# A change to a kernel

A Trainium2 kernel in raw Bass. Each change is traced through the code before it is run; then its result is given, and at the end why.

## The inputs

From the reference program:

~~~python
D_MODEL = 1024
BATCH = 1
SEQ = 256
DEPTH = 2
POOL_WINDOWS = (2, 4, 8, 16)
POOL_GROUP = 128
POOL_WIDTH = POOL_GROUP * len(POOL_WINDOWS)
ATTN_HEADS = 8
HEAD_DIM = 64
ATTN_WIDTH = ATTN_HEADS * HEAD_DIM
MOBA_BLOCK = 256
MOBA_TOPK = 3
Q_CHUNK = 64
RNN_BLOCKS = 10
RNN_BLOCK = 128
RNN_WIDTH = RNN_BLOCKS * RNN_BLOCK
RNN_CONV = 4
RG_C = 8.0
D_FF = 2816
FFN_CONV = 3
EPS = 1e-6
NEG_INF = -1e30
N_EVEN = (DEPTH + 1) // 2
N_ODD = DEPTH // 2
N_MIXERS = 2
N_SSD_LAYERS = (DEPTH + N_MIXERS - 1) // N_MIXERS
N_MLA_LAYERS = DEPTH // N_MIXERS
N_SUBLAYERS = 3
FFN_RES_WEIGHT = 0.5
NORM_EPS = 1e-6
SSD_EXPAND = 2
D_INNER = SSD_EXPAND * D_MODEL
SSD_HEAD_DIM = 64
SSD_HEADS = D_INNER // SSD_HEAD_DIM
SSD_GROUPS = 8
SSD_HEADS_PER_GROUP = SSD_HEADS // SSD_GROUPS
SSD_STATE = 128
SSD_CONV = 5
SSD_CHUNK = 128
SSD_CONV_CH = D_INNER + 2 * SSD_GROUPS * SSD_STATE
SSD_IN = D_INNER + SSD_CONV_CH + 2 * SSD_HEADS
SSD_NORM_GROUP = D_INNER // SSD_GROUPS
MLA_HEADS = 16
def setup_inputs(seed=0):
    out = dict(first_inputs(seed))
    for name, value in second_inputs(seed + 1).items():
        if name != "x":
            out[name + "_2"] = value
    return out
def setup_inputs(seed=0):
    import zlib
    import numpy as np
    out = dict(_drawn_inputs(seed))
    spreads = {}
    factors = {'pa_q_gain': 4.872,
     'pa_k_gain': 5.288,
     'rg_conv_b': 2.82,
     'rg_b_a': 8.0,
     'rg_b_x': 8.0,
     'ffn_conv_b': 4.939,
     'ssd_conv_b_2': 7.462,
     'ssd_d_2': 8.0,
     'ssd_norm_g_2': 3.054,
     'mla_q_norm_g_2': 8.0,
     'mla_kv_norm_g_2': 7.453,
     'mla_q_head_g_2': 8.0,
     'mla_k_head_g_2': 8.0}
    for name, (base, spread) in spreads.items():
        noise = np.random.default_rng([zlib.crc32(name.encode()), seed]).standard_normal(out[name].shape)
        drawn = base * np.exp(spread * noise) if base else spread * noise
        out[name] = jnp.asarray(drawn.astype(out[name].dtype))
    for name, factor in factors.items():
        out[name] = (out[name] * factor).astype(out[name].dtype)
    return out
~~~

## The kernel

This version passes the check below. Parts that the changes do not touch are left out, as marked.

~~~python
from contextlib import ExitStack
import numpy as np
import concourse.bass as bass
from concourse import mybir
F32 = mybir.dt.float32
F32R = mybir.dt.float32r
I32 = mybir.dt.int32
BF16 = mybir.dt.bfloat16
ALU = mybir.AluOpType
ACT = mybir.ActivationFunctionType
AX = mybir.AxisListType
P = 128
T = 256
D = 1024
KD = D // P
# ... lines 16 to 23 left out
SSD_H, SSD_G = 32, 8
# ... lines 25 to 33 left out
STAGES = [("pa_in", 8), ("pa_out", 4), ("f0_up", 22), ("f0_down", 11),
# ... lines 35 to 39 left out
N0, _n = {}, 0
for _name, _s in STAGES:
    N0[_name] = _n
    _n += _s
NSLABS = _n
SLABS = dict(STAGES)
# ... lines 46 to 52 left out
RESID, SUMS, HID, _h = {}, {}, {}, 0
# ... lines 54 to 108 left out
        last = [first + s + 2 for s in range(3 if name == "ssd_out" else 0, slabs - 3)] if name.endswith(("down", "out")) else \
# ... lines 110 to 118 left out
SPLITS, HALVED = [], []
# ... lines 120 to 143 left out
def build(nc, x, slabs, par, con, tab, small, cvec, pos, wmod, out):
    with ExitStack() as ctx:
# ... lines 146 to 159 left out
        HHL = sb("HHL", [P, 2, KF, T], F32R)
        HH, HL = HHL[:, 0], HHL[:, 1]
        A1 = sb("A1", [P, 16, T])
        a2_at = (nc.sbuf_base + 31) // 32 * 32
        A2 = sb("A2", [P, 16, T])
        S = sb("S", [P, 4096])
# ... lines 166 to 215 left out
        psum = ctx.enter_context(nc.psum_tensor("psum", [P, 8, 512], F32))
        bank = [psum[:, b, :] for b in range(8)]
        names = """par_loaded con_loaded ident_loaded slab_begun second_begun late_loaded hi_ready lo_ready slab_used even_evacuated odd_evacuated
# ... lines 219 to 226 left out
            col_turn cols_ready cb_ready expo_ready decay_made mt_ready y_ready yz_ready
            ysq_ready ysq_folded ysum_ready ysum_kept yroot_ready ydiag_ready yspread_ready yn_ready
            yh_ready lat_kept lat_sum lat_root lat_hi lat_row pe_scaled rope_summed
# ... lines 230 to 237 left out
        def col(name, k=0, i=None, step=0):
            if name == "nmix0":
                return CN[:, CON["first_gain"] + k:CON["first_gain"] + k + 1]
            at = COL[name] + k
            return PAR[:, at:at + 1] if i is None else PAR[:, bass.ds(i * step + at, 1)]
# ... lines 243 to 245 left out
            return CN[:, CON[name]:CON[name] + w]
        ident, ones = con_mat("ident"), con_mat("ones")
        def head_window(i):
            at = CON["head_rows"] + 2 - 2 * (i // 4)
            return CN[:, at:at + 32]
        def up_count(name, s):
            return evacuated[s % 2], (EV0, OD0)[s % 2][name] + s // 2 + 1
# ... lines 253 to 258 stand in the diff
        def _(sp):
            front = CON["pair64"]
            sp.dma_start(CN[:, 0:front], con[:, 0:front]).then_inc(q["ident_loaded"], 16)
            for k in range(4):
                sp.dma_start(X[:, 2 * k:2 * k + 2, :], x[:, 2 * k:2 * k + 2, :]).then_inc(x_loaded[k], 16)
            sp.dma_start(raw[:, 0, 0:HALF], slabs[0][:, 0:HALF]).then_inc(q["slab_begun"], 16)
            sp.dma_start(raw[:, 0, HALF:], slabs[0][:, HALF:]).then_inc(raw_loaded[0], 16)
            sp.dma_start(raw[:, 1, 0:HALF], slabs[1][:, 0:HALF]).then_inc(q["second_begun"], 16)
# ... lines 267 to 269 left out
            def load(k, n):
                if n - RAW in FIRST:
                    sp.wait_ge(q["slab_used"], n - RAW + 1)
                else:
                    sp.wait_ge(q["lo_ready"], 2 * (SPLITS[n - RAW] + 1))
# ... lines 275 to 293 left out
        def _(pe):
            mm = nc.tensor.matmul
            norms = [0]
            def three(dst, n, j, xh, xl, start):
                k = SPLITS[n] % SPLIT
                wh, wl = hi[:, k, j * P:(j + 1) * P], lo[:, k, j * P:(j + 1) * P]
                mm(dst, wh, xh, start=start, stop=False, skip_group_check=True)
                mm(dst, wh, xl, start=False, stop=False, skip_group_check=True)
                return mm(dst, wl, xh, start=False, stop=False, skip_group_check=True)
            def up_slab(stage, s, i=None):
# ... lines 304 to 308 left out
                for m in range(2):
                    pe.wait_ge(q["lo_ready"], plus(2 * SPLITS[n] + m + 1, i, 8))
# ... lines 311 to 313 left out
                last.then_inc(q["slab_used"], 1)
# ... lines 315 to 319 left out
            def ssd_slab(s):
# ... lines 321 to 323 left out
                for m in range(1 if SSD_KINDS[s] == "D" else 2):
                    pe.wait_ge(q["lo_ready"], 2 * SPLITS[n] + (2 if SSD_KINDS[s] == "D" else m + 1))
# ... lines 326 to 328 left out
                last.then_inc(q["slab_used"], 1)
            def raw_slab(stage, dst, wide=T, bank_of_sums=3):
# ... lines 331 to 349 left out
                def spread():
                    pe.wait_ge(q["diag_ready"], k + 1)
                    mm(bank[4][:, 0:T], ones, R[:, 0:T], start=True, stop=True).then_inc(q["spread_ready"], 1)
# ... lines 353 to 370 left out
                last.then_inc(q["slab_used"], 1)
            def paced_slab(n, preps, high, low, order=range(KD), steps=range(KD + 1)):
                k = SPLITS[n] % SPLIT
                pe.wait_ge(q["lo_ready"], 2 * SPLITS[n] + 2)
# ... lines 375 to 388 left out
                if KD in steps:
                    last.then_inc(q["slab_used"], 1)
            def paced_up(n, preps, order=range(KD), shift=0, steps=range(KD + 1)):
                b = bank[(n + shift) % 4]
                paced_slab(n, preps,
                           lambda m, half, w, x_, first: mm(b[:, m * T:(m + 1) * T], w, x_,
                                                            start=(first and m == 0 and half == 0), stop=False,
                                                            skip_group_check=True),
                           lambda m, w, x_: mm(b[:, m * T:(m + 1) * T], w, x_, start=False, stop=False,
                                               skip_group_check=True), order, steps)
            def wide(n, s, m, kt, start):
# ... lines 400 to 403 left out
                return mm(dst[:, T:2 * T], lo[:, k, j * P:(j + 1) * P], XHL[:, kt, 0, :], start=False, stop=False,
                          skip_group_check=True)
            def gated_slab(stage, s, i=None):
# ... lines 407 to 410 left out
                for m in range(2):
                    pe.wait_ge(q["lo_ready"], plus(2 * SPLITS[n] + m + 1, i, 8))
                    for kt in range(KD):
                        last = wide(n, s, m, kt, kt == 0)
                last.then_inc(q["slab_used"], 1)
            def both_sums(m, n, j, xhl, start):
# ... lines 417 to 419 left out
                return mm(bank[m][:, 0:T], lo[:, k, j * P:(j + 1) * P], xhl[:, 0, :], start=False, stop=False,
                          skip_group_check=True)
            def ffn_down(stage, up, freed_by):
                n, last_slab = N0[stage], SLABS[stage] - 1
                pe.wait_ge(q["h_ready"], HID[stage] + 1)
                pe.wait_ge(q["lo_ready"], 2 * SPLITS[n] + 2)
# ... lines 426 to 429 left out
                last.then_inc(q["slab_used"], 1)
                with pe.Fori(0, 2) as i:
                    for s in range(1, 5):
                        n = N0[stage] + s
                        pe.wait_ge(q["h_ready"], plus(HID[stage] + s + 1, i, 4))
                        for kk in range(2):
                            pe.wait_ge(q["lo_ready"], plus(2 * SPLITS[n] + kk + 1, i, 8))
# ... lines 437 to 439 left out
                        last.then_inc(q["slab_used"], 1)
                assert last_slab == 10
                for s in (9, 10):
                    n = N0[stage] + s
                    pe.wait_ge(q["h_ready"], HID[stage] + s + 1)
                    pe.wait_ge(q["lo_ready"], 2 * SPLITS[n] + 2)
# ... lines 446 to 456 left out
                    last.then_inc(q["slab_used"], 1)
            def gated_stage(stage, preps, bank_of_sums=3):
                raw_slab(stage, lambda m: psum[:, m, 0:T + 2], T + 2, bank_of_sums)
                paced_slab(N0[stage] + 1, preps,
                           lambda m, half, w, x_, first: mm(psum[:, 2 + m, half:half + T], w, x_,
                                                            start=(first and half == 0), stop=False,
                                                            skip_group_check=True),
                           lambda m, w, x_: mm(psum[:, 2 + m, T:2 * T], w, x_, start=False, stop=False,
                                               skip_group_check=True))
# ... lines 466 to 474 left out
            def up_stage(stage, preps, bank_of_sums=3):
# ... lines 476 to 481 left out
                loops = SLABS[stage] // 4 - 1
                with pe.Fori(0, loops) as i:
                    for s in range(4, 8):
                        up_slab(stage, s, i)
                for s in range(4 + 4 * loops, SLABS[stage]):
                    up_slab(stage, s)
            def down_slab(stage, s, i=None):
                n = N0[stage] + s
                pe.wait_ge(q["h_ready"], plus(HID[stage] + s + 1, i, 4))
                for kk in range(2):
                    pe.wait_ge(q["lo_ready"], plus(2 * SPLITS[n] + kk + 1, i, 8))
                    for m in range(KD):
                        if i is None:
                            xh, xl = HH[:, 2 * s + kk, :], HL[:, 2 * s + kk, :]
                        else:
                            xh = HH[:, bass.ds(i * 8 + 2 * s + kk, 1), :].rearrange("p a t -> p (a t)")
                            xl = HL[:, bass.ds(i * 8 + 2 * s + kk, 1), :].rearrange("p a t -> p (a t)")
# ... lines 499 to 507 stand in the diff
                if loops:
# ... lines 509 to 515 stand in the diff
                s = SLABS[stage] - 1
                n = N0[stage] + s
                pe.wait_ge(q["h_ready"], HID[stage] + s + 1)
                pe.wait_ge(q["lo_ready"], 2 * SPLITS[n] + 2)
                for m in range(KD):
                    for kk in range(2):
                        last = three(bank[4 + m // 2][:, m % 2 * T:(m % 2 + 1) * T], n, kk * KD + m,
                                     HH[:, 2 * s + kk, :], HL[:, 2 * s + kk, :], start=False)
                    if m % 2 and m < KD - 1:
                        last.then_inc(q["pair_summed"], 1)
                last.then_inc(q["slab_used"], 1)
# ... lines 527 to 529 left out
            def attention(done, heads, query, key, value, banks, freed, preps, before, ready, ahead, distances=None):
# ... lines 531 to 533 left out
                def scores(*some):
# ... lines 535 to 540 left out
                    for j in range(2):
                        seen = keys_seen(j)
                        for h in some:
                            last = mm(bank[banks[h % depth]][:, j * T:j * T + seen], query(h, j), key(h)[:, 0:seen],
                                      start=(j == 0 and distances is None), stop=(j == 1), skip_group_check=True)
# ... lines 546 to 594 left out
            def qk_spread(s):
                pe.wait_ge(q["qk_factor"], 1)
                for t in range(2):
                    for r in range(2):
                        i = 2 * PAIRS[s] + t
                        at = 32 * (i % 4) + 2 * (i // 4) + r
                        last = mm(bank[PAIR_BANKS[s]][r * 64:r * 64 + 64, t * T:(t + 1) * T],
                                  ident[:, at:at + 1].to_broadcast([P, 64]), QKF, start=(t == 0), stop=(t == 1),
                                  skip_group_check=True)
# ... lines 604 to 620 left out
            def pool_mix(h):
# ... lines 622 to 624 left out
                if h == 6:
                    pe.wait_ge(q["pooled"], 1)
                    pe.wait_ge(q["late_loaded"], 16 * 4)
                    for g in range(4):
                        last = mm(bank[6 + g // 2][:, g % 2 * T:(g % 2 + 1) * T], SW[:, g, :],
                                  UP[:, 0, g, PAD:PAD + T], start=(g % 2 == 0), stop=(g % 2 == 1),
                                  skip_group_check=True)
# ... lines 632 to 643 left out
            for n in (6, 7):
                for i in range(4):
                    if i % 2 == 0:
                        pe.wait_ge(q["lo_ready"], 2 * SPLITS[n] + i // 2 + 1)
# ... lines 648 to 665 left out
                last.then_inc(q["slab_used"], 1)
# ... lines 667 to 673 left out
            def gates(u):
                pe.wait_ge(*up_count("rg_in", u))
                for t in (2 * u, 2 * u + 1):
# ... lines 677 to 679 left out
                    mm(bank[4 + t % 4][:, 0:T], SW[:, 4 + t, :], S[:, at:at + T], start=True, stop=False,
                       skip_group_check=True)
                    mm(bank[4 + t % 4][:, T:2 * T], SW[:, 14 + t, :], S[:, at:at + T], start=False,
                       stop=True, skip_group_check=True).then_inc(q["ri_ready"], 1)
            raw_slab("rg_in", lambda m: bank[N0["rg_in"] % 4][:, m * T:(m + 1) * T])
            for s in range(1, RNN):
# ... lines 686 to 693 left out
                else:
                    for m in range(2):
                        pe.wait_ge(q["lo_ready"], 2 * SPLITS[n] + m + 1)
# ... lines 697 to 699 left out
                    last.then_inc(q["slab_used"], 1)
# ... lines 701 to 722 left out
            def expo(h):
                if h >= 2:
                    pe.wait_ge(q["decay_made"], h - 1)
                b = 4 + 2 * (h % 2)
                for d in range(2):
# ... lines 728 to 731 left out
                    mm(both, identr[:, :], mask, start=False, stop=False,
                       skip_group_check=True).then_inc(q["expo_ready"], 1)
            def cb(g):
                if g >= 2:
                    pe.wait_ge(q["mt_ready"], 4 * (g - 1))
                for j in range(2):
                    last = mm(bank[g % 2][:, j * T:(j + 1) * T], A2[:, g, j * P:(j + 1) * P], A2[:, 8 + g, :],
                              start=(j == 0), stop=(j == 1), skip_group_check=True)
# ... lines 740 to 760 left out
            def group_sums(g):
                pe.wait_ge(q["ysq_folded"], g + 1)
                to = group_bank(g)
                for j in range(2):
                    at = g % 2 * 512 + j * P
                    last = mm(to[:, j:j + 1], S[:, at:at + P], ones[:, 0:1],
                              start=(j == 0), stop=(j == 1), skip_group_check=True)
                last.then_inc(q["ysum_ready"], 1)
            def spread(g):
# ... lines 770 to 776 stand in the diff
                else:
                    pe.wait_ge(q["yz_ready"], pair - 1)
                if pair % 2 == 0 and pair >= 4:
                    group_sums((pair - 4) // 2)
                pe.wait_ge(q["mt_ready"], 2 * pair + 2)
                for j in range(2):
                    for row in (0, 64):
                        last = mm(bank[2 + pair % 2][row:row + 64, 0:T], XST[:, pair, j, row:row + 64],
# ... lines 785 to 790 stand in the diff
                if pair == 0:
                    pe.wait_ge(*ssd_count(23))
                if pair % 2 == 0 and pair < 14:
# ... lines 794 to 805 stand in the diff
                    for g in range(2, 6):
                        spread(g)
                    group_sums(SSD_G - 2)
                    group_sums(SSD_G - 1)
                if s == 3:
# ... lines 811 to 818 stand in the diff
            paced_up(N0["mla_in"] + 1, 10)
            pe.wait_ge(q["row_kept"], norms[0])
            up_slab("mla_in", 2)
            def latent_sums():
                pe.wait_ge(q["lat_kept"], 3)
                pe.wait_ge(q["x_ready"], 82)
                for c, tiles in ((0, (0, 1, 2)), (2, (3, 4))):
                    for j in range(2):
                        for k in tiles:
                            mm(bank[1][:, c + j:c + j + 1], S[:, (k + 4) * T + j * P:(k + 4) * T + (j + 1) * P],
                               ones[:, 0:1], start=(c == 0 and j == 0 and k == 0), stop=False,
                               skip_group_check=True)
                pe.wait_ge(q["x_ready"], 88)
                pe.wait_ge(q["pe_scaled"], 1)
                for k in (7, 8):
                    mm(bank[3][:, 0:T], ones, S[:, k * T:(k + 1) * T], start=(k == 7), stop=False,
                       skip_group_check=True)
                mm(bank[3][:, T:2 * T], CN[64:96, CON["ones"]:CON["ones"] + P], S[64:96, 9 * T:10 * T],
                   start=False, stop=True, skip_group_check=True).then_inc(q["lat_sum"], 1)
            def rope():
                pe.wait_ge(q["lat_root"], 1)
                pe.wait_ge(q["lat_row"], 1)
                mm(bank[3][:, 0:T], con_mat("rope_sum"), A1[:, 5, :], start=True,
                   stop=True).then_inc(q["rope_summed"], 1)
            def mq_sums(k):
# ... lines 844 to 846 left out
                for g in range(4):
                    at = CON["q_rows"] + 3 + g % 2 * 4 - k
                    last = mm(bank[7][32 * g:32 * g + 4, 0:T], CN[:, at:at + 4], S[:, g * T:(g + 1) * T],
                              start=(k == 0), stop=(k == 3), skip_group_check=True)
                last.then_inc(q["mq_sum"], 2)
            def mq_columns():
                pe.wait_ge(q["mq_rows"], 1)
                heads = ident.rearrange("p (g c) -> p c g", g=4)[:, 0:4, :]
                for j in range(2):
                    last = mm(bank[7][:, T + 16 * j:T + 16 * (j + 1)].rearrange("p (c g) -> p c g", c=4),
                              QSUM[:, j * P:(j + 1) * P], heads, start=(j == 0), stop=(j == 1),
                              skip_group_check=True)
                last.then_inc(q["mq_cols"], 1)
            query_banks = [(4, 5), (6, 0), (1, 2), (4, 5)]
            for s in range(4):
# ... lines 862 to 871 left out
                for m in range(4):
                    if m % 2 == 0:
                        pe.wait_ge(q["lo_ready"], 2 * SPLITS[n] + m // 2 + 1)
# ... lines 875 to 879 left out
                last.then_inc(q["slab_used"], 1)
# ... lines 881 to 888 left out
            for m in range(8):
                if m % 4 == 0:
                    pe.wait_ge(q["lo_ready"], 2 * SPLITS[n] + m // 4 + 1)
# ... lines 892 to 897 left out
                if m % 2:
                    last.then_inc(q["mk_made"] if m < 7 else q["slab_used"], 1)
# ... lines 900 to 910 left out
            def values(r):
                half, j = r // 2, r % 2
                if r == 0:
                    pe.wait_ge(q["lo_ready"], 2 * SPLITS[n] + 2)
# ... lines 915 to 924 left out
                last.then_inc(q["mv_made"] if r < 3 else q["slab_used"], 1)
# ... lines 926 to 954 left out
            def out_tiles(s, m, *kts):
                n = N0["mla_out"] + s
                pe.wait_ge(q["lo_ready"], 2 * SPLITS[n] + m + 1)
# ... lines 958 to 993 left out
            last.then_inc(q["slab_used"], 1)
            out_tiles(1, 0, 4, 5, 6, 7)
            out_tiles(1, 1, *range(KD)).then_inc(q["slab_used"], 1)
# ... lines 997 to 1001 left out
        def _(act):
            f = nc.scalar.activation
            def split_hi(n, i=None, ahead=False):
# ... lines 1005 to 1013 left out
                if k >= SPLIT:
                    act.wait_ge(q["slab_used"], plus(HALVED[k - SPLIT] + 1, i, 4))
                for h in range(2):
# ... lines 1017 to 1019 left out
                    f(hi[:, k % SPLIT, at], raw[:, n % RAW, at], ACT.Copy).then_inc(q["hi_ready"], 1)
            def down_stage(stage, between={}):
                loops = SLABS[stage] // 4 if SLABS[stage] > 8 and not between else 0
                if loops:
                    with act.Fori(0, loops) as i:
                        for s in range(4):
                            split_hi(N0[stage] + s + 2, i)
                for s in range(4 * loops, SLABS[stage] - 1):
                    split_hi(N0[stage] + s + 2)
                    if s in between:
                        between[s]()
            norms = [0]
            def norm(stage, gain=None, layer=0, shift=None, bank_of_sums=3, then=None):
# ... lines 1033 to 1041 left out
                def scaled(kt):
                    if shift is None:
                        f(XG[:, kt, :], X[:, kt, :], ACT.Copy, scale=col(gain, kt)).then_inc(q["xg_ready"], 1)
# ... lines 1045 to 1071 left out
                for kt in range(KD):
# ... lines 1073 to 1075 left out
                    if shift is None:
                        f(XH[:, kt, :], S[:, kt * T:(kt + 1) * T], ACT.Copy).then_inc(q["xh_ready"], 1)
# ... lines 1078 to 1080 left out
                f(R[:, T:2 * T], bank[4][:, 0:T], ACT.Copy).then_inc(q["row_kept"], 1)
# ... lines 1082 to 1089 left out
            def shifts_kept(b, done=None):
                f(tiny[:, 200:202].rearrange("p (a t) -> p a t", t=1), psum[:, b:b + 2, T:T + 1],
                  ACT.Copy).then_inc(q["shift_kept"] if done is None else done, 1)
# ... lines 1093 to 1101 left out
            def conv_ffn(stage, layer):
                def pair(p, i=None):
                    b = p % 2
                    for side in range(2):
# ... lines 1106 to 1111 left out
                        else:
                            act.wait_ge(q["slab_used"], plus(n + 1, i, 4))
                        if side == 0 and p >= 2:
                            act.wait_ge(q["h_ready"], plus(HID[DOWN[stage]] + p - 1, i, 2))
# ... lines 1116 to 1132 left out
            def gated_ffn(stage):
                first = 11 * GATED.index(stage)
                def high(p):
                    act.wait_ge(q["hidden_made"], first + p + 1)
                    buf = S[:, 3072 + p % 2 * 512:3584 + p % 2 * 512]
                    f(HH[:, 2 * p:2 * p + 2, :], buf.rearrange("p (a t) -> p a t", a=2),
                      ACT.Copy).then_inc(q["hh_made"], 1)
                def keep_half(s):
                    act.wait_ge(q["slab_used"], N0[stage] + s + 1)
# ... lines 1142 to 1148 left out
                    f(S[:, 1024 + s % 2 * 512:1536 + s % 2 * 512].rearrange("p (a t) -> p a t", a=2),
                      psum[:, b:b + 2, T:2 * T], ACT.Copy).then_inc(q["half_kept"], 1)
# ... lines 1151 to 1169 left out
            def attention(done, heads, scale, scores, first, also, begun=None, first_keys=T):
# ... lines 1171 to 1181 left out
                def keep_pair(p):
                    act.wait_ge(q["head_ready"], done + 2 * p + 2)
                    f(XH[:, first + p, :], bank[4 + p % 2][:, 0:T], ACT.Copy).then_inc(q["cat_hi"], 1)
# ... lines 1185 to 1188 left out
                for h in range(heads):
# ... lines 1190 to 1196 left out
                    f(S[:, at:at + kept], bank[2 + h % 2][:, 0:kept], ACT.Copy).then_inc(q["turned_ready"], 1)
# ... lines 1198 to 1205 left out
            for s in range(8):
# ... lines 1207 to 1209 left out
                if s:
                    act.wait_ge(q["slab_used"], s + 1)
# ... lines 1212 to 1215 left out
                if s < 4:
                    f(S[:, s * 512:(s + 1) * 512], b[:, :], ACT.Square).then_inc(q["qk_kept"], 1)
                    f(A1[:, 2 * s:2 * s + 2, :], b[:, :].rearrange("p (a t) -> p a t", a=2), ACT.Copy,
                      scale=col("q_gain" if s < 2 else "k_gain")).then_inc(evacuated[s % 2], 1)
                elif s < 6:
                    if s == 4:
                        act.wait_ge(q["pool_steps"], 1)
                    f(UP[:, 0, 2 * s - 8:2 * s - 6, PAD:PAD + T],
                      b[:, :].rearrange("p (a t) -> p a t", a=2), ACT.Copy).then_inc(evacuated[s % 2], 1)
# ... lines 1225 to 1233 left out
            def pool_tiles(h):
                if h == 6:
                    act.wait_ge(q["pool_mixed"], 1)
                    for g in range(4):
                        f(XH[:, g, :], bank[6 + g // 2][:, g % 2 * T:(g % 2 + 1) * T], ACT.Copy,
                          scale=col("pool_scale", g)).then_inc(q["cat_hi"], 1)
# ... lines 1240 to 1245 left out
            def softplus_1():
# ... lines 1247 to 1249 left out
                f(tiny[:, 50:51], col("a_log"), ACT.Exp).then_inc(q["decay_z"], 1)
# ... lines 1251 to 1270 left out
            for s in range(RNN):
# ... lines 1272 to 1276 left out
                if s:
                    act.wait_ge(q["slab_used"], n + 1)
# ... lines 1279 to 1287 left out
                elif s == 5:
                    f(GG[:, 0:2, :], bank[n % 4].rearrange("p (a t) -> p a t", a=2),
                      ACT.Copy).then_inc(q["rg_evacuated"], 1)
# ... lines 1291 to 1308 left out
            def high(u):
                act.wait_ge(q["rg_state"], u + 1)
                f(HH[:, 2 * u:2 * u + 2, :], GG[:, 2 * u:2 * u + 2, :], ACT.Copy).then_inc(q["rg_high"], 1)
# ... lines 1312 to 1317 left out
            act.wait_ge(q["slab_used"], N0["rg_in"] + 10)
# ... lines 1319 to 1341 left out
            def keep_turned(r):
                act.wait_ge(q["xs_turn"], r + 1)
                f(XST[:, r // 2 * 4:r // 2 * 4 + 4, r % 2, :], bank[4 + r % 4].rearrange("p (a t) -> p a t", a=4),
                  ACT.Copy).then_inc(q["xs_turned"], 1)
            def exps(h):
# ... lines 1347 to 1354 left out
                f(E[:, 2:6:3, :], bank[b + 1][:, 0:T].rearrange("p (a t) -> p a t", a=2), ACT.Exp,
                  bias=cols[:, 1, 32 + h:33 + h]).then_inc(q["decay_made"], 1)
            for s in range(25):
# ... lines 1358 to 1365 left out
                act.wait_ge(q["slab_used"], n + 1)
# ... lines 1367 to 1383 left out
                elif s == 24:
                    f(LAST_TANH, b[:, :], ACT.Tanh, scale=0.5)
                    f(A1[:, 14:16, :], b.rearrange("p (a t) -> p a t", a=2), ACT.Copy,
                      scale=0.5).then_inc(q["gate_kept"], 1)
                elif SSD_KINDS[s] == "Z":
                    z = SSD_Z.index(s)
                    f(A1[:, 2 * z:2 * z + 2, :], b.rearrange("p (a t) -> p a t", a=2),
# ... lines 1391 to 1404 left out
                if s in (12, 13, 15, 16):
                    r = 2 * (12, 13, 15, 16).index(s)
                    keep_turned(r)
                    keep_turned(r + 1)
                if s == 23:
                    ssd_silu(15)
            def group_squares(g):
# ... lines 1412 to 1425 stand in the diff
            round_y(2)
            split_hi(N0["ssd_out"] + 2)
            round_y(3)
            round_y(4)
            split_hi(N0["ssd_out"] + 3)
            round_y(5)
            round_y(6)
            split_hi(N0["ssd_out"] + 4)
            round_y(7)
            for s in range(3, SLABS["ssd_out"] - 1):
                split_hi(N0["ssd_out"] + s + 2)
# ... lines 1437 to 1439 left out
            down_stage("g01_down")
# ... lines 1441 to 1443 left out
            down_stage("g10_down")
            act.wait_ge(q["mod_ready"], 5)
            norm("mla_in", None, 1, 24)
            for s in range(3):
# ... lines 1448 to 1450 left out
                act.wait_ge(q["slab_used"], n + 1)
# ... lines 1452 to 1469 left out
            def rope_rows(odd):
# ... lines 1471 to 1473 left out
                f(KH[rows, odd:MLA_H:2, :],
                  KR[rows, :].rearrange("p (a t) -> p a t", a=1).to_broadcast([64, MLA_H // 2, T]),
                  ACT.Copy).then_inc(q["rope_laid"], 1)
            for u in range(8):
# ... lines 1478 to 1481 left out
                else:
                    act.wait_ge(q["slab_used"], n + 1)
# ... lines 1484 to 1498 left out
            for u in range(4):
                if u < 3:
                    act.wait_ge(q["mk_made"], u + 1)
                else:
                    act.wait_ge(q["slab_used"], N0["mla_ukv"] + 1)
# ... lines 1504 to 1513 left out
            for r in range(4):
                if r < 3:
                    act.wait_ge(q["mv_made"], r + 1)
                else:
                    act.wait_ge(q["slab_used"], N0["mla_ukv"] + 2)
# ... lines 1519 to 1533 left out
        def _(dve):
            v = nc.vector
            step = Steps(dve, q["vec_steps"])
            stt = v.scalar_tensor_tensor
# ... lines 1538 to 1543 left out
            def split_lo(n, i=None, halves=(0, 1), ahead=False):
# ... lines 1545 to 1549 left out
                for h in halves:
                    dve.wait_ge(q["hi_ready"], plus(2 * k + h + 1, i, 8))
                    at = slice(h * HALF, (h + 1) * HALF)
                    v.tensor_tensor(lo[:, k % SPLIT, at], raw[:, n % RAW, at],
                                    hi[:, k % SPLIT, at].bitcast(F32), ALU.subtract).then_inc(q["lo_ready"], 1)
# ... lines 1555 to 1558 left out
            def down_stage(stage, between={}, mods=0):
                loops = SLABS[stage] // 4 if SLABS[stage] > 8 and not between and not mods else 0
                if loops:
                    with dve.Fori(0, loops) as i:
                        for s in range(4):
                            split_lo(N0[stage] + s + 2, i)
                for s in range(4 * loops, SLABS[stage] - 2):
                    split_lo(N0[stage] + s + 2)
                    if s in between:
                        between[s]()
                    if s < SLABS[stage] - 3:
                        modulation(mods)
# ... lines 1571 to 1583 left out
            def low_sums(stage, gate):
                for k in range(4):
                    if k < 3:
                        dve.wait_ge(q["lows_summed"], 3 * FFN_DOWN.index(stage) + k + 1)
                    else:
                        dve.wait_ge(q["slab_used"], N0[stage] + SLABS[stage] - 1)
# ... lines 1590 to 1596 left out
            def residual(stage, gate=None, more=True):
# ... lines 1598 to 1602 left out
                for k in range(4):
                    if k == 3 and more:
                        fold_squares(norms[0], (2,))
                    if stage in HID:
# ... lines 1607 to 1609 left out
                        else:
                            dve.wait_ge(q["slab_used"], N0[stage] + SLABS[stage])
                    else:
# ... lines 1613 to 1616 left out
                        dve.wait_ge(q["slab_used"], n + 1)
# ... lines 1618 to 1690 left out
            def hidden(buf, stage, p, i=None, made=None):
# ... lines 1692 to 1696 left out
                v.tensor_tensor(hl, two(buf), hh.bitcast(F32), ALU.subtract).then_inc(q["h_ready"], 1)
            def conv_ffn(stage, layer, gelus):
                def pair(p, i=None):
                    b = p % 2
                    for side in range(2):
# ... lines 1702 to 1704 left out
                        if n in FIRST:
                            source = S[:, 2560:3072]
                            dve.wait_ge(q["slab_used"], n + 1)
# ... lines 1708 to 1738 left out
            def gated_ffn(stage, mods=0):
# ... lines 1740 to 1745 left out
                def low(p):
                    dve.wait_ge(q["hh_made"], first + p + 1)
                    buf = S[:, 3072 + p % 2 * 512:3584 + p % 2 * 512]
                    v.tensor_tensor(HL[:, 2 * p:2 * p + 2, :], two(buf), HH[:, 2 * p:2 * p + 2, :].bitcast(F32),
                                    ALU.subtract).then_inc(q["h_ready"], 1)
# ... lines 1751 to 1823 left out
            dve.wait_ge(q["slab_used"], 1)
# ... lines 1825 to 1867 left out
            dve.wait_ge(q["slab_used"], 8)
# ... lines 1869 to 1915 left out
            for s in range(8):
# ... lines 1917 to 1921 left out
                if s == 0:
                    source = S[:, 3584:4096]
                    dve.wait_ge(q["slab_used"], n + 1)
# ... lines 1925 to 1952 left out
            def rest(u):
                dve.wait_ge(q["rg_high"], u + 1)
                v.tensor_tensor(tiles(HL, u), tiles(GG, u), tiles(HH, u).bitcast(F32),
                                ALU.subtract).then_inc(q["h_ready"], 1)
# ... lines 1957 to 2052 left out
                                  bank[4][:, 0:128].rearrange("p (a t) -> p a t", a=2)).then_inc(q["cols_ready"], 1)
            def gate_y(pair):
                t = S[:, 2048 + pair % 2 * T:2048 + (pair % 2 + 1) * T]
                dve.wait_ge(q["y_ready"], pair + 1)
                if pair % 2 == 0 and pair >= 4:
                    g = (pair - 4) // 2
                    dve.wait_ge(q["ysum_ready"], g + 1)
                    kept = v.tensor_copy(tiny[:, 64 + 2 * g:66 + 2 * g], group_bank(g))
                    if g in (1, 5):
                        kept.then_inc(q["ysum_kept"], 1)
                step.link(stt(out=t, in0=XS[:, pair, :], scalar=col("skip", pair),
                              in1=bank[2 + pair % 2][:, 0:T], op0=ALU.mult, op1=ALU.add))
                v.tensor_tensor(A1[:, pair, :], A1[:, pair, :], t, ALU.mult).then_inc(q["yz_ready"], 1)
            def diagonal(g):
                for j in range(2):
                    last = v.tensor_scalar(A2[:, g, j * P:(j + 1) * P], ident,
                                           tiny[:, 96 + 2 * g + j:97 + 2 * g + j], None, ALU.mult)
                last.then_inc(q["ydiag_ready"], 1)
# ... lines 2071 to 2077 stand in the diff
                dve.wait_ge(q["yh_ready"], g + 1)
                v.tensor_tensor(HL[:, 2 * g:2 * g + 2, :], A1[:, 2 * g:2 * g + 2, :],
                                HH[:, 2 * g:2 * g + 2, :].bitcast(F32), ALU.subtract).then_inc(q["h_ready"], 1)
            dve.wait_ge(q["cols_ready"], 1)
            for h in range(SSD_H):
                E, g = EX[h % 4], h // 4
                dve.wait_ge(q["decay_made"], h + 1)
                step.link(v.tensor_tensor(E[:, 0:4:3, :], E[:, 0:4:3, :], E[:, 4:6, :], ALU.add))
# ... lines 2086 to 2088 left out
                    dve.wait_ge(q["y_ready"], (h - 4) // 2 + 1)
                v.tensor_tensor(MT[h % 4].rearrange("p (j t) -> p j t", j=2),
                                E[:, 0:4, :].rearrange("p (j a) t -> p j (a t)", j=2),
                                two(bank[g % 2][:, :]), ALU.mult).then_inc(q["mt_ready"], 1)
                if h % 2 and 3 <= h < 31:
                    gate_y(h // 2 - 1)
                if h == 4:
# ... lines 2096 to 2108 stand in the diff
            dve.wait_ge(q["yroot_ready"], 2)
            diagonal(2)
            diagonal(3)
            group_rest(1)
            split_lo(N0["ssd_out"] + 1)
            diagonal(4)
            diagonal(5)
            scale_group(2)
            dve.wait_ge(q["ysum_ready"], 8)
            v.tensor_copy(tiny[:, 76:80], bank[3][:, T:T + 4]).then_inc(q["ysum_kept"], 1)
            scale_group(3)
            group_rest(2)
            split_lo(N0["ssd_out"] + 2)
            group_rest(3)
# ... lines 2123 to 2125 left out
            scale_group(4)
            group_rest(4)
            scale_group(5)
            split_lo(N0["ssd_out"] + 3)
            group_rest(5)
            scale_group(6)
            group_rest(6)
            split_lo(N0["ssd_out"] + 4)
            scale_group(7)
            group_rest(7)
            for s in range(3, SLABS["ssd_out"] - 2):
                split_lo(N0["ssd_out"] + s + 2)
                if s < SLABS["ssd_out"] - 3:
                    modulation(MODS_PER["ssd_out"])
# ... lines 2140 to 2149 left out
            for s in range(3):
# ... lines 2151 to 2159 left out
                for t in (2 * s, 2 * s + 1):
# ... lines 2161 to 2167 left out
                    else:
                        v.tensor_tensor(A1[:, 5, :], src, CS[:, :], ALU.mult).then_inc(q["pe_scaled"], 1)
# ... lines 2170 to 2246 left out
        def _(pool):
# ... lines 2248 to 2253 left out
            pool.dma_start(A2[:, 0:12, :].rearrange("p a t -> p (a t)"), small).then_inc(q["late_loaded"], 16)
            pool.dma_start(A2[:, 12:16, :].rearrange("p a t -> p (a t)"), tab[:, 0:4 * T]).then_inc(q["late_loaded"], 16)
# ... lines 2256 to 2414 left out
~~~

## The check

Each version is built for the chip and then run in the instruction-level simulator with its race detector on. The run must end, and the outputs must be finite and agree with the reference within bounds. A version can fail by a data race, a semaphore race, a deadlock, NaN or inf, wrong values, a read of memory that it has not written, or a refusal by the build. The simulator fills memory that was never written with NaN and refuses most reads of bytes that still belong to an earlier tile. The race detector takes semaphore waits and drains, with what follows from them, as order. Queue order serves between TensorE's matmuls and transposes, except in the row-tile case below; on another engine it does not order a compute instruction's write after an earlier compute instruction's read, whatever the distance. It also counts as data races, when nothing orders them, two engines on one PSUM bank and 32-partition quadrant, reads included; two matmuls from different row tiles of one tiling mode into one bank and quadrant; and two Pool instructions in which different Q7 cores both read or both write the same 16 partitions, the cores being counted from each operand's start partition. A wait on an engine's compute instruction covers its earlier compute instructions. Most reads of SBUF or PSUM bytes last written under another tensor's name are refused, padding included.

## Change 1, to the kernel above

~~~diff
--- before.py
+++ after.py
@@ -253,6 +253,8 @@
         def group_bank(g):
             at = T + 2 * (g == SSD_G - 1)
             return bank[2 if g < SSD_G - 2 else 3][:, at:at + 2]
+        def spread_bank(g):
+            return bank[g % 4][:, 0:T] if g else bank[3][:, T:2 * T]
         def ssd_count(s):
             return (q["conv_kept"], SSD_CONV[s] + 1) if s in SSD_CONV else (q["gate_kept"], SSD_GATE[s] + 1)
         @block.sync
@@ -499,9 +501,9 @@
                         last = three(bank[4 + m // 2][:, m % 2 * T:(m % 2 + 1) * T], n, kk * KD + m,
                                      xh, xl, start=False)
                 return last.then_inc(q["slab_used"], 1)
-            def down_stage(stage, before=None):
+            def down_stage(stage, before=None, begun=0):
                 pe.wait_ge(q["h_ready"], HID[stage] + 1)
-                for b in range(4, 8):
+                for b in range(8 if begun else 4, 8):
                     mm(bank[b][:, 0:2], zero[:, :], zero[:, 0:2], start=True, stop=False,
                        skip_group_check=True)
                 loops = SLABS[stage] // 4 if SLABS[stage] > 8 else 0
@@ -509,7 +511,7 @@
                     with pe.Fori(0, loops) as i:
                         for s in range(4):
                             down_slab(stage, s, i)
-                for s in range(4 * loops, SLABS[stage] - 1):
+                for s in range(4 * loops + begun, SLABS[stage] - 1):
                     if before is not None:
                         before(s)
                     down_slab(stage, s)
@@ -770,7 +772,8 @@
                 pe.wait_ge(q["ydiag_ready"], g + 1)
                 if g >= 4:
                     pe.wait_ge(q["yn_ready"], g - 3)
-                mm(bank[g % 4][:, 0:T], ones, A2[:, g, :], start=True, stop=True).then_inc(q["yspread_ready"], 1)
+                mm(spread_bank(g), ones, A2[:, g, :], start=(g > 0), stop=True,
+                   skip_group_check=(g == 0)).then_inc(q["yspread_ready"], 1)
             def outputs(pair):
                 if pair < 2:
                     pe.wait_ge(*ssd_count((24, 21)[pair]))
@@ -785,6 +788,8 @@
                                   MT[2 * pair % 4 + row // 64][:, j * T:(j + 1) * T], start=(j == 0), stop=(j == 1),
                                   skip_group_check=True)
                 last.then_inc(q["y_ready"], 1)
+                if pair == 11:
+                    spread(0)
             for pair in range(16):
                 if pair < 15:
                     expo(2 * pair + 2)
@@ -794,12 +799,8 @@
                     cb(pair // 2 + 1)
                 if pair < 15:
                     expo(2 * pair + 3)
-                if pair == 15:
-                    spread(0)
                 if pair:
                     outputs(pair - 1)
-            outputs(15)
-            spread(1)
             def ssd_rest(s):
                 if s == 1:
                     pe.wait_ge(q["yz_ready"], 16)
@@ -811,8 +812,22 @@
                     spread(6)
                 if s == 4:
                     spread(7)
+            def first_output(ms):
+                n = N0["ssd_out"]
+                for m in ms:
+                    for kk in range(2):
+                        last = three(bank[4 + m // 2][:, m % 2 * T:(m % 2 + 1) * T], n, kk * KD + m,
+                                     HH[:, kk, :], HL[:, kk, :], start=(m % 2 == 0 and kk == 0))
+                return last
+            pe.wait_ge(q["decay_made"], SSD_H - 1)
+            pe.wait_ge(q["h_ready"], HID["ssd_out"] + 1)
+            pe.wait_ge(q["lo_ready"], 2 * SPLITS[N0["ssd_out"]] + 2)
+            first_output(range(0, 4))
+            outputs(15)
             pe.wait_ge(q["decay_made"], SSD_H)
-            down_stage("ssd_out", ssd_rest)
+            first_output(range(4, KD)).then_inc(q["slab_used"], 1)
+            spread(1)
+            down_stage("ssd_out", ssd_rest, begun=1)
             gated_stage("g01_up", 8)
             gated_stage("g10_up", 9)
             raw_slab("mla_in", lambda m: bank[m][:, 0:T + 2], T + 2)
@@ -1412,14 +1427,15 @@
                 act.wait_ge(q["yz_ready"], 2 * g + 2)
                 f(S[:, g % 2 * 512:(g % 2 + 1) * 512].rearrange("p (a t) -> p a t", a=2),
                   A1[:, 2 * g:2 * g + 2, :], ACT.Square).then_inc(q["ysq_ready"], 1)
+            def round_y(g):
+                act.wait_ge(q["yn_ready"], g + 1)
+                f(HH[:, 2 * g:2 * g + 2, :], A1[:, 2 * g:2 * g + 2, :], ACT.Copy).then_inc(q["yh_ready"], 1)
             for h in range(2, SSD_H):
                 exps(h)
                 if h % 4 == 3 and h >= 7:
                     group_squares((h - 7) // 4)
-            def round_y(g):
-                act.wait_ge(q["yn_ready"], g + 1)
-                f(HH[:, 2 * g:2 * g + 2, :], A1[:, 2 * g:2 * g + 2, :], ACT.Copy).then_inc(q["yh_ready"], 1)
-            round_y(0)
+                if h == 28:
+                    round_y(0)
             split_hi(N0["ssd_out"] + 1)
             round_y(1)
             group_squares(SSD_G - 1)
@@ -2071,7 +2087,7 @@
             def scale_group(g):
                 dve.wait_ge(q["yspread_ready"], g + 1)
                 for k in (2 * g, 2 * g + 1):
-                    last = stt(out=A1[:, k, :], in0=A1[:, k, :], scalar=col("snorm", k), in1=bank[g % 4][:, 0:T],
+                    last = stt(out=A1[:, k, :], in0=A1[:, k, :], scalar=col("snorm", k), in1=spread_bank(g),
                                op0=ALU.mult, op1=ALU.mult)
                 last.then_inc(q["yn_ready"], 1)
             def group_rest(g):
@@ -2096,13 +2112,14 @@
                     dve.wait_ge(*ssd_count(24))
                     step.link(stt(out=A1[:, 14:16, :], in0=two(LAST_TANH), scalar=1.0, in1=A1[:, 14:16, :],
                                   op0=ALU.add, op1=ALU.mult))
-                if h == 28:
+                if h == 20:
                     dve.wait_ge(q["yroot_ready"], 1)
                     diagonal(0)
                     diagonal(1)
-                if h == 30:
+                if h == 26:
                     scale_group(0)
-            group_rest(0)
+                if h == 29:
+                    group_rest(0)
             gate_y(14)
             gate_y(15)
             scale_group(1)
~~~

### Trace

1. Inventory of the diff, in order.
 - `spread_bank(g)` is new: group 0 moves from bank 0 to `bank[3][:, T:2 * T]`; the others keep `bank[g % 4][:, 0:T]`.
 - `down_stage` gains `begun`; with 1 it skips the zero matmuls on banks 4-7 and skips slab 0.
 - `spread` writes `spread_bank(g)`, with start=False for g=0.
 - `outputs(11)` now ends with `spread(0)`.
 - The late `spread(0)`, `outputs(15)` and `spread(1)` leave their places.
 - `first_output` is new: slab 0 of ssd_out into banks 4-7, around `outputs(15)`, with one `slab_used` increment; `spread(1)` follows it.
 - ACT: `round_y(0)` moves to h=28.
 - DVE: `scale_group` reads `spread_bank`; diagonals 0 and 1 move to h=20, `scale_group(0)` to h=26 and `group_rest(0)` to h=29.

2. Written-bits for `spread(0)`. `outputs(11)` writes `bank[2 + pair % 2]` = bank 3, columns 0:T. Its j=0 matmuls have start=True for row 0 (partitions 0-63) and row 64 (partitions 64-127). The Trainium skill's page on PSUM says that such a matmul clears the bits of the whole 2 KiB bank over the quadrants it writes. All four quadrants are therefore clear in columns T:2T when `spread(0)` arrives with start=False, and it overwrites. Values are right here.

3. Does the diagonal arrive in time, or is there a cycle? `spread(0)` waits `ydiag_ready` >= 1, now made at DVE h=20 after `yroot_ready` >= 1. The root depends on `ysum_kept`, incremented by `gate_y(6)` (g=1), which runs at h=15. The ACT loop printed for these heads holds no root, so the root does not stand behind exps 21-31 there; its own lines are left out. `outputs(11)` waits `mt_ready` >= 24, that is DVE head 23, already past h=20. No cycle appears in the printed lines.

4. Does diagonal(0) or diagonal(1) overwrite a B tile still in use? `A2[:, 0, :]` and `A2[:, 1, :]` are read by `cb(0)` and `cb(1)`. Head 20 multiplies bank 1, made by `cb(5)`, and TensorE completes its matmuls in order. The wait for that bank is in left-out lines 2086 to 2088.

5. Bank 3 after `spread(0)`. The next writer is `outputs(13)`, which waits `mt_ready` >= 28. DVE reaches 28 at h=27, after `scale_group(0)` at h=26, so that wait covers the read. The start of `outputs(13)` clears bits only and leaves data. `outputs(12)` uses bank 2. This pair is ordered.

6. Bank 3 around `spread(0)` itself, pair 11 by hand. On PE, in loop trip pair=12, the order is `expo(26)`, `cb(7)`, `expo(27)`, then `outputs(11)`. The last matmul of `outputs(11)` carries `last.then_inc(q["y_ready"], 1)`, bringing the count to 12. Then `spread(0)` issues its own matmul into bank 3, columns T:2T, all 128 partitions, with only `yspread_ready` on it.
 On DVE, `if h % 2 and 3 <= h < 31: gate_y(h // 2 - 1)` gives `gate_y(11)` at h=25. It does `dve.wait_ge(q["y_ready"], pair + 1)`, that is 12, and the `stt` reads `bank[2 + pair % 2][:, 0:T]`, bank 3, all partitions. Is this read ordered against the matmul of `spread(0)`?

7. Order with the spread before the read: y_ready 12 is met by the matmul before `spread(0)`, so it does not cover it. Among the other waits on the way are `decay_made` 25 and 26. Heads 24 and 25 come from `expo(24)` and `expo(25)`, issued in trip pair=11, before `spread(0)`. The first DVE wait on `yspread_ready` is in `scale_group(0)` at h=26, after `gate_y(11)`. Pair 11 is odd, so the `ysum_ready` wait is skipped; at its strongest the printed `y_ready` wait for h=24 or 25 asks for 11. None covers the spread.

8. Order with the read before the spread: `spread(0)` waits only `ydiag_ready` >= 1, from h=20, since g < 4 skips the `yn_ready` wait. `outputs(11)` before it waits `yz_ready` >= 10 (`gate_y(9)`) and `mt_ready` >= 24 (head 23, which precedes `gate_y(10)` at h=23). Neither reaches `gate_y(11)`; it needs the result of `outputs(11)`. Neither direction is closed. The columns differ, but the Trainium skill's page on PSUM says collisions go by bank and 32-partition quadrant, disjoint columns included. In the older code `group_sums` stood before the outputs of its pair, hence under that pair's y_ready; `spread(0)` here stands after.

9. Are the two close in time? The spread is one 256-column matmul immediately behind the increment, and DVE may already be waiting on y_ready for pair 11. If DVE is later in practice, the missing edge still remains.

10. `first_output`. `decay_made` >= 31 means exps(30) has read banks 4 and 5, so m 0-3 are safe; `decay_made` >= 32 precedes m 4-7 in banks 6 and 7. start=True comes at even m with kk=0, once per bank; odd m at kk=0 finds clear bits and overwrites, and kk=1 adds. Later slabs use start=False, so dropping the zero matmuls is consistent.

11. `h_ready` for slab 0: `scale_group(0)` at h=26 lets `round_y(0)` run after exps(28); `group_rest(0)` at h=29 raises it. PE supplies `expo(29)` to `expo(31)` by pair=14, ahead of the new wait. There is no cycle in the printed waits. Whether HH and HL share bytes with decay buffers is in left-out declarations.

12. `spread(1)` writes bank 1 after `outputs(15)`, whose `mt_ready` >= 32 covers the DVE reads of bank 1 by group 7. Diagonal 1 is long made.

13. Weighing: values, written-bits and progress hold in the printed lines. The unordered pair is the `spread(0)` write of bank 3 against the `gate_y(11)` read of bank 3, present on every schedule as a missing order. The forecast is a data race reported as a PSUM bank conflict during pair 11, ahead of any comparison of outputs.

Verdict before the run: it fails with a data race (chance of passing: 7 in 100).

### Result

The version failed with a data race.

~~~text
PsumBankConflict: PSUM bank conflict (core 0): DVE READ(psum) and the earlier PE WRITE(psum) both use PSUM bank 3, partitions 0-31, and nothing orders them: the earlier instruction is PE instruction #6553 and engine DVE is only synchronized with PE instructions through #6552.
Prior Instruction I-6566 :  PE Matmult wait:S[ydiag_ready]>=1 out=[dt.float32@psum_set+1792:[[4096, 128], [1, 256]]] in=[dt.float32@A2_set:[[4096, 128], [1, 256]], dt.float32@CN_set+128:[[888, 128], [1, 128]]] start_tensor_calc=False stop_tensor_calc=True tile_size=(128, 128) tile_position=(0, 0)  update:S[yspread_ready]++1
Current Instruction I-15785 : DVE TensorScalarPtr wait:S[y_ready]>=12 out=[dt.float32@S_set+2304:[[4096, 128], [1, 256]]] in=[dt.float32@XS_54_set+2816:[[4096, 128], [1, 256]], dt.float32@PAR_set+867:[[900, 128], [1, 1]], dt.float32@psum_set+1536:[[4096, 128], [1, 256]]] op0=AluOpType.mult reverse0=False op1=AluOpType.add reverse1=False apply_transpose=False is_tensor_scalar_addr=False is_scalar_tensor_tensor=True is_tensor_tensor_scan=False negate_second_output=False  update:S[vec_steps]++1
~~~

## Trying a fix

Steps 6 to 8 found it. PE I-6566 is `spread(0)`, writing bank 3 behind `outputs(11)`; DVE I-15785 is the `stt` of `gate_y(11)`, whose y_ready >= 12 reaches only PE #6552, one short of #6553. The spread must stand before that increment.

~~~diff
--- before.py
+++ after.py
@@ -783,4 +783,6 @@
                     group_sums((pair - 4) // 2)
                 pe.wait_ge(q["mt_ready"], 2 * pair + 2)
+                if pair == 11:
+                    spread(0)
                 for j in range(2):
                     for row in (0, 64):
@@ -789,6 +791,4 @@
                                   skip_group_check=True)
                 last.then_inc(q["y_ready"], 1)
-                if pair == 11:
-                    spread(0)
             for pair in range(16):
                 if pair < 15:
~~~

y_ready >= 12 now covers the spread, and `yz_ready` >= 10 puts `gate_y(9)`, the previous reader of bank 3, before it. `outputs(9)` left the bits of columns T:2T clear, so start=False overwrites; the starts of `outputs(11)` clear bits and keep the data. mt_ready >= 24 already implies the diagonal, so no cycle is added. The remaining risk is a hidden fault in `first_output` or in the earlier `round_y(0)`. Chance of passing: 82 in 100.

The patched version passed the check.

The run confirms that the order of `spread(0)` and `gate_y(11)` cures the fault; the patched version was not run on a chip. It gives up no permitted overlap: `spread(0)` and the read in `gate_y(11)` use one bank and its quadrants, so they may never run together. `y_ready` 12 now comes after the spread, so `gate_y(11)` waits for it. The cause's "must stand before that increment" is too strong: a wait for `yspread_ready` >= 1 in `gate_y(11)`, ahead of its `stt`, would order the pair too.

## Why change 1 failed

The deciding rule is bank and quadrant, not columns; the check's text and the Trainium skill's PSUM page agree. Before the change `spread(0)` wrote bank 0, which `gate_y` never reads; it followed `outputs(13)`, whose `mt_ready` >= 28 covers heads 24 to 27, the last readers of that bank. By that page a chip is harmed where the accesses overlap: error 1004 and mostly wrong data for the reader. This kernel on a chip was not run.

The trace in hindsight. The forecast was right, and steps 6 to 8 decided it, with both missing directions. Step 3's dependence of the root on `ysum_kept`, step 4's wait for the `cb` result and step 11's doubt about HH and HL memory rested on left-out lines. The patched version keeps `round_y(0)` at h=28, `first_output` and the diagonals at h=20, so those doubts close for the simulator. It also keeps the start=False of step 2, whose reasoning holds in the new place because `outputs(9)` cleared the same bits.

To carry over. When a matmul is placed anywhere after the one that signals a bank's reader, check whether it writes that same PSUM bank and quadrant, even in other columns: the earlier increment does not cover it, so another wait must order the two, in one direction or the other.
